# A change to a kernel

A Trainium2 kernel in raw Bass. Each change is traced through the code before it is run; then its result is given, and at the end why.

## The inputs

From the reference program:

~~~python
D_MODEL = 1024
BATCH = 1
SEQ = 256
DEPTH = 2
RMS_EPS = 1e-6
MASK_VALUE = -1e30
LB_FLOOR = 1e-20
ATT_DK = 64
ATT_HEADS = D_MODEL // (2 * ATT_DK)
ATT_DV = 2 * ATT_DK
ATT_QK_WIDTH = ATT_HEADS * 2 * ATT_DK
ATT_V_WIDTH = ATT_HEADS * ATT_DV
ATT_BLOCK = 128
POOL_WINDOWS = (2, 4, 8, 16)
POOL_GROUPS = 4
POOL_WIDTH = D_MODEL
POOL_GW = POOL_WIDTH // POOL_GROUPS
HGRN_DK = 128
HGRN_DV = 128
HGRN_HEADS = D_MODEL // HGRN_DV
HGRN_K_WIDTH = HGRN_HEADS * HGRN_DK
HGRN_V_WIDTH = HGRN_HEADS * HGRN_DV
HGRN_CHUNK = 64
N_BRANCHES = 3
IN_SIZES = (ATT_QK_WIDTH, ATT_QK_WIDTH, ATT_V_WIDTH, POOL_WIDTH,
            HGRN_K_WIDTH, HGRN_K_WIDTH, HGRN_V_WIDTH, HGRN_V_WIDTH, N_BRANCHES * D_MODEL)
IN_COLS = sum(IN_SIZES)
PEER_HEADS = 8
PEER_DQ = 256
PEER_DHALF = PEER_DQ // 2
PEER_NKEYS = 128
PEER_NEXPERTS = PEER_NKEYS * PEER_NKEYS
PEER_TOPK = 16
PEER_TOKEN_BLOCK = 128
kernel_name = "hybrid_diffattn_pool_hgrn2_peer_adaln"
_drawn_inputs = setup_inputs
def setup_inputs(seed: int = 0) -> dict:
    key = jax.random.key(seed)
    ks = jax.random.split(key, 19)
    D = D_MODEL
    def nrm(k, shape, scale):
        return jax.random.normal(k, shape, jnp.float32) * scale
    return {
        "x": nrm(ks[0], (BATCH, SEQ, D), 1.0),
        "c": nrm(ks[1], (BATCH, D), 1.0),
        "ada_w": nrm(ks[2], (DEPTH, D, 6 * D), 0.5 * D ** -0.5),
        "ada_b": nrm(ks[3], (DEPTH, 6 * D), 0.02),
        "norm_mix_g": 1.0 + nrm(ks[4], (DEPTH, D), 0.05),
        "w_in": nrm(ks[5], (DEPTH, D, IN_COLS), D ** -0.5),
        "diff_lambda": nrm(ks[6], (DEPTH, 4, ATT_DK), 0.1),
        "diff_subln_g": 1.0 + nrm(ks[7], (DEPTH, ATT_DV), 0.05),
        "pool_w": nrm(ks[8], (DEPTH, POOL_GROUPS, POOL_GW, POOL_GW), POOL_GW ** -0.5),
        "pool_scale": 1.0 + nrm(ks[9], (DEPTH, POOL_WIDTH), 0.05),
        "hgrn_lower_bounds": 1.0 + nrm(ks[10], (DEPTH, HGRN_K_WIDTH), 0.1),
        "hgrn_norm_g": 1.0 + nrm(ks[11], (DEPTH, HGRN_DV), 0.05),
        "w_out": nrm(ks[12], (DEPTH, D, D), D ** -0.5),
        "norm_ffn_g": 1.0 + nrm(ks[13], (DEPTH, D), 0.05),
        "peer_w_query": nrm(ks[14], (DEPTH, D, PEER_HEADS * PEER_DQ), D ** -0.5),
        "peer_sub_keys": nrm(ks[15], (DEPTH, 2, PEER_NKEYS, PEER_DHALF), PEER_DHALF ** -0.5),
        "peer_u": nrm(ks[16], (DEPTH, PEER_NEXPERTS, D), D ** -0.5),
        "peer_v": nrm(ks[17], (DEPTH, PEER_NEXPERTS, D), 1.0),
        "final_g": 1.0 + nrm(ks[18], (D,), 0.05),
    }
def setup_inputs(seed=0):
    import zlib
    import numpy as np
    out = dict(_drawn_inputs(seed))
    spreads = {}
    factors = {'hgrn_lower_bounds': 26.098}
    for name, (base, spread) in spreads.items():
        noise = np.random.default_rng([zlib.crc32(name.encode()), seed]).standard_normal(out[name].shape)
        drawn = base * np.exp(spread * noise) if base else spread * noise
        out[name] = __import__('jax').numpy.asarray(drawn.astype(out[name].dtype))
    for name, factor in factors.items():
        out[name] = (out[name] * factor).astype(out[name].dtype)
    return out
~~~

## The kernel

This version passes the check below. Parts that the changes do not touch are left out, as marked.

~~~python
import math
from contextlib import ExitStack
import concourse.bass as bass
from concourse import mybir
F32 = mybir.dt.float32
U32 = mybir.dt.uint32
U8 = mybir.dt.uint8
I32 = mybir.dt.int32
ALU = mybir.AluOpType
ACT = mybir.ActivationFunctionType
AX = mybir.AxisListType.X
P = 128
D = 1024
T = 256
NT = T // P
DEPTH = 2
KC = D // P
HEADS = 8
PAIRS = HEADS // 2
SECT = 11
AQ, AK, AV, PP, HQ, HF, HI, HG, ZA, ZP, ZR = range(SECT)
LEVELS = 7
CROSS = LEVELS
WINDOWS = (2, 4, 8, 16)
EPS = 1e-6
FLOOR = 1e-20
MASKED = -1e33
NEXP = 16384
TOPK = 16
GROUP = 4
GROUPS = TOPK // GROUP
HGROUPS = NT * GROUPS
LGROUPS = HEADS * HGROUPS
CH = 256
ADA_CHUNKS = 2 * D // CH
BLOCKS = (3, 2)
BLOCK0 = (0, 3 * HEADS)
BIG = 2.0 ** 32
LN_BIG = 32 * math.log(2.0)
B_Z = (0, 1, 2)
B_S0, B_S1, B_LA, B_LB, B_O = 3, 4, 5, 6, 7
B_Q, B_SC, B_ADA = 0, 1, (2, 3)
B_ACC = 4
B_WO = ((0, 1), (2, B_LB))
B_KEYS = B_S1
B_H = ((B_S0, B_LA), (B_S1, B_O))
UNITS = 6
MIX_CHAIN = tuple(150 + 2 * n for n in BLOCKS)
PEER_CHAIN = 99
def lambda_init(layer):
    return 0.8 - 0.6 * math.exp(-0.3 * layer)
def mixed(l):
    return (HEADS + 1) * l + 1
def dotted(l):
    return (LGROUPS + 1) * l + 1
def summed(l):
    return (LGROUPS + 4) * l + 4
class Chain:
    def __init__(self, eng, sem):
        self.eng, self.sem, self.base, self.n = eng, sem, 0, 0
    def __call__(self, ins):
        ins.then_inc(self.sem, 1)
        self.n += 1
    def sync(self):
        self.eng.wait_ge(self.sem, self.base + self.n)
def build(nc, x, c, ada_w, ada_b, norm_mix_g, w_in, diff_lambda, diff_subln_g, pool_w, pool_scale,
          hgrn_lower_bounds, hgrn_norm_g, w_out, norm_ffn_g, peer_w_query, peer_sub_keys,
          peer_u, peer_v, final_g, out):
    with ExitStack() as ctx:
        def sb(name, shape, dt=F32):
            return ctx.enter_context(nc.sbuf_tensor(name, shape, dt))
        def sem(name):
            return ctx.enter_context(nc.semaphore(name))
        PS = ctx.enter_context(nc.psum_tensor("PS", [P, 8, 512], F32))
        def bank(b):
            return PS[:, b, :]
        xs = sb("xs", [P, NT, D])
        tok = sb("tok", [P, NT, D])
        hT = sb("hT", [P, KC, T])
        ada = sb("ada", [P, 6, D])
        braw = sb("braw", [P, 2, 4, CH])
        gain = braw[:, 1].rearrange("p k n -> p (k n)")
        ones = sb("ones", [P, P])
        wbuf = [sb(f"wbuf{j}", [P, KC * SECT * P]) for j in range(2)]
        wz = [w[:].rearrange("p (k s n) -> p k s n", k=KC, s=SECT) for w in wbuf]
        wo_sb = wbuf[0][:, 0:KC * D].rearrange("p (k n) -> p k n", k=KC)
        ubuf = wbuf[0][:, 0:2 * GROUP * D].rearrange("p (b s d) -> p b s d", b=2, s=GROUP)
        vbuf = wbuf[1][:, 0:2 * GROUP * D].rearrange("p (b s d) -> p b s d", b=2, s=GROUP)
        ring = [sb(f"ring{j}", [P, KC * CH]) for j in range(2)]
        ringv = [r[:].rearrange("p (k n) -> p k n", k=KC) for r in ring]
        XD = ring[0][:].rearrange("p (l t) -> p l t", l=8)
        PW = 16 + T
        pt = [ring[1][:, i * 2 * PW:(i + 1) * 2 * PW].rearrange("p (h t) -> p h t", h=2) for i in range(2)]
        pooled = ring[1][:, 4 * PW:4 * PW + 2 * T].rearrange("p (h t) -> p h t", h=2)
        AT = ring[1][:, 4 * PW + 2 * T:4 * PW + 2 * T + 384].rearrange("p (b q) -> p b q", b=3)
        MSZ = 3328
        M = sb("M", [P, 2 * MSZ])
        firstv = ringv + [wbuf[1][:, i * KC * CH:(i + 1) * KC * CH].rearrange("p (k n) -> p k n", k=KC)
                          for i in range(2)]
        def mreg(j, off, n):
            return M[:, j * MSZ + off:j * MSZ + off + n]
        qk = [mreg(j, 0, 512).rearrange("p (a t) -> p a t", a=2) for j in range(2)]
        hq = [mreg(j, 512, 256) for j in range(2)]
        e3 = [mreg(j, 768, 768).rearrange("p (a t) -> p a t", a=3) for j in range(2)]
        e4 = [mreg(j, 1536, 1024).rearrange("p (t a n) -> p t a n", t=2, a=4) for j in range(2)]
        vg = [mreg(j, 2560, 512).rearrange("p (t a n) -> p t a n", t=2, a=2) for j in range(2)]
        av = [mreg(j, 3072, 256).rearrange("p (t n) -> p t n", t=2) for j in range(2)]
        cb = M[:, 0:1024].rearrange("p (k n) -> p k n", k=KC)
        diag = M[:, 1024:2048].rearrange("p (b s n) -> p b s n", b=2, s=GROUP)
        qT = M[:, 2048:2560].rearrange("p (a t) -> p a t", a=2)
# ... lines 111 to 123 left out
        AH = sb("AH", [P, 3, P])
# ... lines 125 to 146 left out
        lamr = sb("lamr", [P, 256])
        part = [sb("part", [P, CH])[:], lamr[:]]
        subg = sb("subg", [P, P])
        ng = sb("ng", [P, P])
# ... lines 151 to 171 left out
        gel = [sb(f"gel{b}", [P, GROUP]) for b in range(2)]
        s_par, s_x, s_bias, s_gain = sem("s_par"), sem("s_x"), sem("s_bias"), sem("s_gain")
        s_small, s_keys, s_wo, s_pw = sem("s_small"), sem("s_keys"), sem("s_wo"), sem("s_pw")
        s_w = [sem("s_w0"), sem("s_w1")]
# ... lines 176 to 192 left out
        s_chunk = sem("s_chunk")
        s_adaadd = sem("s_adaadd")
        s_gused = sem("s_gused")
        s_lamd, s_lame = sem("s_lamd"), sem("s_lame")
        s_smused = sem("s_smused")
        s_ms, s_rs = sem("s_ms"), sem("s_rs")
        s_tok = sem("s_tok")
        s_tp = sem("s_tp")
        s_hTa, s_hTd = sem("s_hTa"), sem("s_hTd")
        s_z, s_zev = sem("s_z"), sem("s_zev")
        s_F, s_ln = sem("s_F"), sem("s_ln")
        s_sc, s_mx, s_exp = sem("s_sc"), sem("s_mx"), sem("s_exp")
        s_D, s_E, s_X = sem("s_D"), sem("s_E"), sem("s_X")
        s_A, s_atp, s_at, s_avp = sem("s_A"), sem("s_atp"), sem("s_at"), sem("s_avp")
        s_lv, s_AH, s_op = sem("s_lv"), sem("s_AH"), sem("s_op")
        s_pooled, s_y = sem("s_pooled"), sem("s_y")
        s_mix = sem("s_mix")
        s_wod = sem("s_wod")
        s_q0, s_q0ev = sem("s_q0"), sem("s_q0ev")
        s_psc0 = sem("s_psc0")
        s_kt, s_kte = sem("s_kt"), sem("s_kte")
        s_qev, s_psc, s_scfree = sem("s_qev"), sem("s_psc"), sem("s_scfree")
        s_rmx, s_rexp, s_route = sem("s_rmx"), sem("s_rexp"), sem("s_route")
        s_dot, s_gel, s_diag, s_vacc = sem("s_dot"), sem("s_gel"), sem("s_diag"), sem("s_vacc")
        s_peer = sem("s_peer")
        s_fin = sem("s_fin")
        w_in_v = [w_in[l].rearrange("(k p) (s n) -> k p s n", p=P, s=SECT) for l in range(DEPTH)]
        ada_w_v = [ada_w[l].rearrange("(k p) n -> p k n", p=P) for l in range(DEPTH)]
        wq_v = [peer_w_query[l].rearrange("(k p) n -> p k n", p=P) for l in range(DEPTH)]
        u_rows = peer_u.rearrange("l e d -> (l e) d")
        v_rows = peer_v.rearrange("l e d -> (l e) d")
        WTAIL = range(-(-2 * GROUP * D // (SECT * P)), KC)
        def brow(v, n):
            return v.rearrange("(o n) -> o n", o=1).to_broadcast([P, n])
        def block_part(l, jm, p):
            return (jm * BLOCKS[l] + p) % 2
        def block_cols(m, p):
            return m * CH if p == 2 else m * (2 * CH) + (2 * D + p * CH)
        def apart(eng):
            eng.nop(nofuse=True)
        block = ctx.enter_context(nc.Block())
        @block.sync
        def _(sp):
            sp.dma_start(rows24[0:8, :], c.rearrange("o (k n) -> (o k) n", k=8)).then_inc(s_par, 16)
            sp.dma_start(rows24[8:24, :], hgrn_lower_bounds.rearrange("l (k n) -> (l k) n", k=8)
                         ).then_inc(s_par, 16)
            def load_small(l):
                sp.dma_start(lamr[:], brow(diff_lambda[l].rearrange("a n -> (a n)"), 256)).then_inc(s_small, 16)
                sp.dma_start(subg[:], brow(diff_subln_g[l], P)).then_inc(s_small, 16)
                sp.dma_start(ng[:], brow(hgrn_norm_g[l], P)).then_inc(s_small, 16)
            adaf = ada[:].rearrange("p a n -> p (a n)")
            def load_bias_row(l, lo, hi):
                sp.dma_start(adaf[0:1, lo:hi], ada_b[l:l + 1, lo:hi]).then_inc(s_bias, 16)
            def load_gain(v):
                sp.dma_start(gain, brow(v, D)).then_inc(s_gain, 16)
            def load_first(i):
                sp.dma_start(firstv[i % 4], ada_w_v[0][:, :, i * CH:(i + 1) * CH]).then_inc(s_r[i % 4], 16)
            def load_wq(l, h, j):
                sp.dma_start(ringv[j], wq_v[l][:, :, bass.ds(h * CH, CH)]).then_inc(s_r[j], 16)
            for i in range(4):
                load_first(i)
            sp.dma_start(adaf[:, 0:2 * D], brow(ada_b[0, 0:2 * D], 2 * D)).then_inc(s_bias, 16)
            sp.dma_start(xs[:], x[0].rearrange("(t p) d -> p t d", p=P)).then_inc(s_x, 16)
            for i in range(4, ADA_CHUNKS):
                sp.wait_ge(s_chunk, i - 3)
                load_first(i)
                if i == 4:
                    load_gain(norm_mix_g[0])
            load_small(0)
            load_bias_row(0, 2 * D, 6 * D)
            for l in range(DEPTH):
                def load_w(h, j, chunks=range(KC)):
                    for k in chunks:
                        sp.dma_start(wz[j][:, k], w_in_v[l][k][:, :, bass.ds(h * P, P)]).then_inc(s_w[j], 16)
                def load_pool(g):
                    sp.dma_start(pwt[:], pool_w[l, bass.ds(g, 1), :, :].rearrange("o (h p) d -> p (o h) d", p=P)
                                 ).then_inc(s_pw, 16)
                    sp.dma_start(psc[:].rearrange("p a n -> p (a n)"),
                                 pool_scale[l:l + 1, bass.ds(g * T, T)].to_broadcast([P, T])).then_inc(s_pw, 16)
                def load_blocks(m, first=False):
                    for p in range(BLOCKS[l]):
                        b = m * BLOCKS[l] + (BLOCK0[l] + p)
                        layer = l + 1 if p == 2 else l
                        cols = m * CH if p == 2 else m * (2 * CH) + (2 * D + p * CH)
                        for s in range(2):
                            if not (first and l == 0 and p == 0):
                                sp.wait_ge(s_bused, b * 2 + (s - 1))
                            sp.dma_start(braw[:, s], ada_w_v[layer][:, 4 * s:4 * s + 4, bass.ds(cols, CH)]
                                         ).then_inc(s_b[s], 16)
                if l == 0:
                    load_w(0, 0)
                    sp.wait_ge(s_chunk, ADA_CHUNKS)
                    load_w(1, 1)
                else:
                    load_w(0, 0, WTAIL)
                    load_w(1, 1, WTAIL)
                    sp.wait_ge(s_dot, dotted(l - 1) + LGROUPS)
                    load_w(0, 0, range(WTAIL[0]))
                    sp.wait_ge(s_vacc, summed(l - 1) + LGROUPS)
                    load_w(1, 1, range(WTAIL[0]))
                    sp.wait_ge(s_peer, l)
                    load_bias_row(l, 2 * D, 6 * D)
                load_pool(0)
                sp.wait_ge(s_gused, 2 * l + 1)
                if l == 0:
                    sp.wait_ge(s_tok, 1)
                    load_bias_row(1, 0, 2 * D)
                load_blocks(0, True)
                with sp.Fori(1, PAIRS) as g:
                    for j in range(2):
                        sp.wait_ge(s_z, UNITS * HEADS * l + (g * 2 + (j - 1)) * UNITS)
                        load_w(g * 2 + j, j)
                        load_blocks(g * 2 + (j - 1))
                    sp.wait_ge(s_mix, g * 2 + mixed(l))
                    load_pool(g)
                sp.wait_ge(s_z, UNITS * (HEADS * l + 7))
                sp.dma_start(wo_sb, w_out[l].rearrange("(k p) n -> p k n", p=P)).then_inc(s_wo, 16)
                load_blocks(HEADS - 1)
                sp.wait_ge(s_bused, 2 * (BLOCK0[l] + HEADS * BLOCKS[l]))
                load_gain(norm_ffn_g[l])
                sp.wait_ge(s_mix, mixed(l) + HEADS - 1)
                sp.dma_start(keys_raw, peer_sub_keys[l].rearrange("a k d -> k a d")).then_inc(s_keys, 16)
                sp.wait_ge(s_lv, HEADS * (l + 1))
                load_wq(l, 0, 0)
                sp.wait_ge(s_gused, 2 * l + 2)
                load_gain(norm_mix_g[l + 1] if l + 1 < DEPTH else final_g)
                if l + 1 < DEPTH:
                    load_small(l + 1)
                with sp.Fori(1, HEADS) as h:
                    sp.wait_ge(s_chunk, h + (ADA_CHUNKS + HEADS * l))
                    load_wq(l, h, 0)
            sp.wait_ge(s_fin, 1)
            sp.dma_start(out[0].rearrange("(t p) d -> p t d", p=P), tok[:]).then_inc(s_out, 16)
            sp.wait_ge(s_out, 16)
        @block.gpsimd
        def _(pool):
            pc = Chain(pool, s_pc)
            pc(nc.gpsimd.memset(ident[:], 0.0))
            pc.sync()
            nc.gpsimd.affine_select(out=ident[:], in_=ident[:], compare_op=ALU.not_equal, fill=1.0, base=0,
                                    pattern=[[-1, P]], channel_multiplier=1).then_inc(s_id, 1)
            pc(nc.gpsimd.memset(ones[:], 1.0))
            pc(nc.gpsimd.memset(pb[:], 0.0))
            pc(nc.gpsimd.memset(mhalf[:], -0.5))
            pc(nc.gpsimd.memset(resetr[:], 1.0))
            iscr = hT[:].rearrange("p k t -> p (k t)").bitcast(I32)
            pc(nc.gpsimd.iota(iscr[:, 0:384], pattern=[[1, 384]], base=-P, channel_multiplier=-1))
            pc(nc.gpsimd.iota(iscr[:, 384:400], pattern=[[1, 16]], base=0, channel_multiplier=0))
            fm = tok[:].rearrange("p t d -> p (t d)")[:, 0:LEVELS * P].rearrange("p (l n) -> p l n", l=LEVELS)
            pc(nc.gpsimd.memset(fm, 1.0))
            pc.sync()
            pc(nc.gpsimd.memset(resetr[:, 0:1], 0.0))
            pc(nc.gpsimd.memset(resetr[:, P:P + 1], 0.0))
            for i in range(LEVELS):
                m = 1 << i
                v = fm[:, i, :].rearrange("p (c b m) -> p c b m", c=2, m=m)
                nb = P // 2 // m
                pc.sync()
                pc(nc.gpsimd.affine_select(out=v, in_=v, compare_op=ALU.is_ge, fill=0.0, base=0,
                                           pattern=[[0, 2], [-2 * m, nb], [0, m]], channel_multiplier=1))
                pc.sync()
                last = nc.gpsimd.affine_select(out=v, in_=v, compare_op=ALU.is_ge, fill=0.0, base=m - 1,
                                               pattern=[[0, 2], [2 * m, nb], [0, m]], channel_multiplier=-1)
                if i < LEVELS - 1:
                    pc(last)
            last.then_inc(s_const, 1)
            pool.wait_ge(s_cstv, 1)
            for a in (0, 256):
                n = 256 if a == 0 else 128
                off = 0 if a == 0 else 128
                nc.gpsimd.affine_select(out=nd[:, a:a + n], in_=nd[:, a:a + n], compare_op=ALU.is_ge, fill=MASKED,
                                        base=P - off, pattern=[[-1, n]], channel_multiplier=1).then_inc(s_const, 1)
            def rsqrt(k, n, width, c=0):
                pool.wait_ge(s_ms, k + 1)
                apart(pool)
                pc(nc.gpsimd.tensor_scalar(rsb[:, c:c + n], ms[:, c:c + n], 1.0 / width, EPS, ALU.mult, ALU.add))
                pc.sync()
                nc.gpsimd.tensor_tensor(rs[:, c:c + n], rsb[:, c:c + n], mhalf[:, 0:n], ALU.pow).then_inc(s_rs, 1)
            NR = HEADS + 3
            for l in range(DEPTH):
# ... lines 373 to 376 left out
                def block_sums(m, jm, p, first=False):
                    b = m * BLOCKS[l] + (BLOCK0[l] + p)
                    o = part[block_part(l, jm, p)]
                    for s in range(2):
                        w = braw[:, s]
                        pool.wait_ge(s_b[s], b * 16 + 16)
                        pc(tt(w, w, cact[:, 4 * s:4 * s + 4].unsqueeze(2).to_broadcast([P, 4, CH]), ALU.mult))
                        pc.sync()
                        pc(tt(w[:, 0:2], w[:, 0:2], w[:, 2:4], ALU.add))
# ... lines 386 to 396 left out
                    pool.wait_ge(s_bused, b * 2 + 2)
                    tt(o[0:1, :], o[0:1, :], ada[:].rearrange("p a n -> p (a n)")[0:1, bass.ds(cols, CH)], ALU.add
                       ).then_inc(s_part, 1)
                def step(m, jm, more):
                    if BLOCKS[l] == 3:
                        block_sums(m, jm, 2)
                    rsqrt(m + (NR * l + 1), 4, P)
                    if more:
                        block_sums(m + 1, 1 - jm, 0)
                        block_sums(m + 1, 1 - jm, 1)
# ... lines 407 to 419 left out
                def gather_u(h, gi):
                    t, q = gi // GROUPS, gi % GROUPS
                    if q == 0:
                        pool.wait_ge(s_route, h * NT + (2 * HEADS * l + t + 1))
                    if l or gi or not isinstance(h, int) or h:
                        pool.wait_ge(s_dot, h * HGROUPS + (dotted(l) + gi - 1))
                    apart(pool)
                    for s in range(GROUP):
                        k = q * GROUP + s
                        nc.gpsimd.indirect_dma_start(
                            out=ubuf[:, gi % 2, s, :], out_offset=None, in_=u_rows,
                            in_offset=bass.IndirectOffsetOnAxis(ap=idx[t][:, k:k + 1], axis=0)).then_inc(s_u[gi % 2], 16)
                def gather_v(h, gi):
                    t, q = gi // GROUPS, gi % GROUPS
                    pool.wait_ge(s_vacc, h * HGROUPS + (summed(l) + gi - 1))
                    apart(pool)
                    for s in range(GROUP):
                        k = q * GROUP + s
                        nc.gpsimd.indirect_dma_start(
                            out=vbuf[:, gi % 2, s, :], out_offset=None, in_=v_rows,
                            in_offset=bass.IndirectOffsetOnAxis(ap=idx[t][:, k:k + 1], axis=0)).then_inc(s_v[gi % 2], 16)
                def head(h, more):
                    for gi in range(HGROUPS):
                        if gi + 1 < HGROUPS:
                            gather_u(h, gi + 1)
                        elif more:
                            gather_u(h + 1, 0)
                        gather_v(h, gi)
# ... lines 448 to 453 left out
        def _(act):
# ... lines 455 to 457 left out
            def evac_hT(l, n, b):
                act.wait_ge(s_tp, 12 * l + 4 * n + b + 1)
                nc.scalar.activation(hT[:, 2 * b:2 * b + 2, :].rearrange("p k t -> p (k t)"), bank(b),
                                     ACT.Copy).then_inc(s_hTa, 1)
            for l in range(DEPTH):
# ... lines 463 to 467 left out
                def unit_ready(n, u):
                    act.wait_ge(s_z, (n + H0) * UNITS + (u + 1))
# ... lines 470 to 510 left out
                    nc.scalar.activation(xf, xf, ACT.Exp).then_inc(s_E, 1)
                    if n is not None:
                        evac(n, jn, 1)
                        if jn == 0:
                            act.wait_ge(s_pooled, g + (PAIRS * l + 1))
                        evac(n, jn, 2)
                        for u in range(3, UNITS):
                            evac(n, jn, u)
                if l:
                    act.wait_ge(s_mix, mixed(l) - 1)
                for u in range(UNITS):
                    evac(0, 0, u)
                with act.Fori(0, PAIRS - 1) as g:
                    step(g * 2 + 1, g * 2, 0, g)
                    step(g * 2 + 2, g * 2 + 1, 1, g)
                step(HEADS - 1, HEADS - 2, 0, PAIRS - 1)
                step(None, HEADS - 1, 1, PAIRS - 1)
                act.wait_ge(s_kt, l + 1)
                nc.scalar.activation(keysT.rearrange("p a d -> p (a d)"), bank(B_KEYS)[:, 0:256],
                                     ACT.Copy).then_inc(s_kte, 1)
                evac_hT(l, 1, 3)
                for t in range(NT):
                    for i in range(2):
                        act.wait_ge(s_tp, 12 * l + 8 + 2 * t + i + 1)
                        nc.scalar.activation(hT[:, 4 * i:4 * i + 4, t * P:(t + 1) * P],
                                             bank(B_H[t][i]).rearrange("p (k n) -> p k n", k=4), ACT.Copy
                                             ).then_inc(s_hTa, 1)
                    if t == 0:
                        act.wait_ge(s_q0, l + 1)
                    else:
                        act.wait_ge(s_chunk, ADA_CHUNKS + HEADS * l + 1)
                    nc.scalar.activation(qT[:, :, t * P:(t + 1) * P],
                                         bank(2 * t)[:, 0:2 * P].rearrange("p (a n) -> p a n", a=2), ACT.Copy
                                         ).then_inc(s_q0ev if t == 0 else s_qev, 1)
                def q_evac(h):
                    act.wait_ge(s_chunk, h + (ADA_CHUNKS + HEADS * l + 1))
                    nc.scalar.activation(qT.rearrange("p a t -> p (a t)"), bank(B_Q), ACT.Copy).then_inc(s_qev, 1)
                def route_exp(h, t):
                    act.wait_ge(s_rmx, h * NT + (2 * HEADS * l + t + 1))
                    nc.scalar.activation(ge[:], ts[:], ACT.Exp, bias=rmx[:, 0:1],
                                         accum_out=rmx[:, 1:2]).then_inc(s_rexp, 1)
                def head(h, more):
                    for gi in range(HGROUPS):
                        act.wait_ge(s_dot, h * HGROUPS + (dotted(l) + gi + 1))
                        nc.scalar.activation(gel[gi % 2][:], dots[gi % 2][:], ACT.Gelu).then_inc(s_gel, 1)
                        if gi == 2:
                            route_exp(h, 1)
                            if more:
                                q_evac(h + 1)
                        if gi == GROUPS + 2 and more:
                            route_exp(h + 1, 0)
                route_exp(0, 0)
                with act.Fori(0, HEADS - 1) as h:
                    head(h, True)
                head(HEADS - 1, False)
        @block.tensor
        def _(pe):
            mm = nc.tensor.matmul
            pe.wait_ge(s_id, 1)
            pe.wait_ge(s_par, 32)
            nc.tensor.transpose(bank(B_Q)[:, 0:24], rows24[:], ident[0:24, 0:24]).then_inc(s_colps, 1)
            pe.wait_ge(s_cb, 1)
            for n in range(ADA_CHUNKS):
                pe.wait_ge(s_r[n % 4], 16 * (n // 4 + 1))
                if n >= 2:
                    pe.wait_ge(s_adaadd, n - 1)
                for k in range(KC):
                    i = mm(bank(B_ADA[n % 2])[:, 0:CH], cb[:, k, :], firstv[n % 4][:, k, :],
                           start=(k == 0), stop=(k == KC - 1))
                i.then_inc(s_chunk, 1)
            def transpose_tok(b):
                for k in (2 * b, 2 * b + 1):
                    for t in range(NT):
                        o = (k % 2) * T + t * P
                        i = nc.tensor.transpose(bank(b)[:, o:o + P], tok[:, t, k * P:(k + 1) * P], ident[:])
                i.then_inc(s_tp, 1)
            NR = HEADS + 3
            for l in range(DEPTH):
                H0 = HEADS * l
                pe.wait_ge(s_tok, 3 * l + 1)
                for b in range(4):
                    transpose_tok(b)
                pe.wait_ge(s_hTa, 10 * l + 2)
                pe.wait_ge(s_hTd, 2 * l + 2)
                def project(n, j, u):
                    b = bank(B_Z[u % 3])
                    if u == 0:
                        pe.wait_ge(s_w[j], (n - j) * (64) + (64 * H0 + 128))
                    if not (isinstance(n, int) and n == 0 and u < 3):
                        pe.wait_ge(s_zev, (n + H0) * UNITS + (u - 2))
                    elif l:
                        pe.wait_ge(s_zev, H0 * UNITS)
                    if u < 3:
                        for i, s in enumerate(((AQ, AK), (HQ, HF), (PP,))[u]):
                            for k in range(KC):
                                ins = mm(b[:, i * T:(i + 1) * T], wz[j][:, k, s, :], hT[:, k, :],
                                         start=(k == 0), stop=(k == KC - 1))
                    elif u in (3, 4):
                        t = u - 3
                        for k in range(KC):
                            ins = mm(b, hT[:, k, t * P:(t + 1) * P], wz[j][:, k, HI:ZP + 1, :],
                                     start=(k == 0), stop=(k == KC - 1))
                    else:
                        for t in range(NT):
                            for k in range(KC):
                                ins = mm(b[:, t * 256:(t + 1) * 256], hT[:, k, t * P:(t + 1) * P],
                                         wz[j][:, k, AV:ZR + 1:ZR - AV, :], start=(k == 0), stop=(k == KC - 1))
                    ins.then_inc(s_z, 1)
                def out_proj(t, hf, chunks):
                    for k in chunks:
                        i = mm(bank(B_WO[t][hf]), hT[:, k, t * P:(t + 1) * P], wo_sb[:, k, hf * 512:(hf + 1) * 512],
                               start=(k == 0), stop=(k == KC - 1))
                    return i
                def step(n, m, jm, g):
                    jn = 1 - jm
                    one = H0 + 1
                    def block_total(p, dst):
                        pe.wait_ge(s_part, m * BLOCKS[l] + (BLOCK0[l] + p + 1))
                        mm(dst, ones[:], part[block_part(l, jm, p)], start=True, stop=True).then_inc(s_pused, 1)
                    def proj(u):
                        if n is not None:
                            project(n, jn, u)
                        elif u == 0:
                            pe.wait_ge(s_zev, UNITS * (H0 + HEADS))
                            pe.wait_ge(s_mix, mixed(l) + HEADS - 2)
                            for b in range(3):
                                transpose_tok(b)
                        elif u == 1:
                            pe.wait_ge(s_hTa, 10 * l + 5)
                            pe.wait_ge(s_wo, 16 * (l + 1))
                            out_proj(0, 0, range(KC - 2))
                            out_proj(0, 1, range(KC - 2))
# ... lines 643 to 647 left out
                    for a, b in enumerate((B_S0, B_S1)):
                        r = slice(64 * a, 64 * a + 64)
                        mm(bank(b)[:, 0:256], qk[jm][r, 0, P:T], qk[jm][r, 1, :], start=True, stop=True)
                        i = mm(bank(b)[:, 256:384], qk[jm][r, 0, 0:P], qk[jm][r, 1, 0:P], start=True, stop=True)
                    i.then_inc(s_sc, 1)
                    proj(1)
                    proj(2)
                    pe.wait_ge(s_X, m + one)
                    for lv in range(LEVELS + 1):
                        if lv == CROSS:
                            i = mm(bank(B_LB)[:, 384:512], XD[:, lv, 0:P], XD[:, lv, P:T], start=True, stop=True)
                            continue
                        b, o = (B_LA, lv * P) if lv < 4 else (B_LB, (lv - 4) * P)
                        for ck in range(2):
                            right = XD[:, lv, ck * P:(ck + 1) * P].rearrange(
                                "p (b w m) -> p b w m", w=2, m=1 << lv)[:, :, 1, :]
                            mm(bank(b)[:, o + 64 * ck:o + 64 * ck + 64], XD[:, lv, ck * P:(ck + 1) * P], right,
                               start=True, stop=True)
                    for ck in range(2):
                        i = mm(bank(B_O)[:, ck * P:(ck + 1) * P], kk[:, ck * P:(ck + 1) * P],
                               hq[jm][:, ck * P:(ck + 1) * P], start=True, stop=True)
                    i.then_inc(s_lv, 1)
# ... lines 670 to 675 left out
                    pe.wait_ge(s_at, m + one)
                    mm(bank(B_S1)[:, 0:P], AT[:, 2, :], av[jm][:, 0, :], start=True, stop=True)
                    mm(bank(B_S1)[:, P:2 * P], AT[:, 0, :], av[jm][:, 0, :], start=True, stop=False)
                    mm(bank(B_S1)[:, P:2 * P], AT[:, 1, :], av[jm][:, 1, :], start=False, stop=True
                       ).then_inc(s_avp, 1)
                    proj(4)
                    pe.wait_ge(s_AH, m + one)
                    block_total(1, bank(B_O)[:, 256:512])
                    if BLOCKS[l] == 3:
                        block_total(2, bank(B_LB)[:, 0:256])
                    mm(bank(B_O)[:, 0:P], AH[:, 0, :], vg[jm][:, 0, 0, :], start=True, stop=True)
                    mm(bank(B_O)[:, P:2 * P], AH[:, 1, :], vg[jm][:, 1, 0, :], start=True, stop=False)
                    mm(bank(B_O)[:, P:2 * P], AH[:, 2, :], vg[jm][:, 0, 0, :], start=False, stop=True
                       ).then_inc(s_op, 1)
                    if jm == 1:
                        pe.wait_ge(s_pooled, g + (PAIRS * l + 1))
                        pe.wait_ge(s_pw, g * 32 + (32 * PAIRS * l + 32))
                        for t in range(NT):
                            for hf in range(2):
                                i = mm(bank(B_LA)[:, t * T:(t + 1) * T], pooled[:, hf, t * P:(t + 1) * P],
                                       pwt[:, hf, :], start=(hf == 0), stop=(hf == 1))
                        i.then_inc(s_y, 1)
# ... lines 698 to 718 left out
                for t in range(NT):
# ... lines 720 to 730 left out
                    for a in range(2):
                        for k in range(KC):
                            i = mm(bank(2 * t)[:, a * P:(a + 1) * P], ringv[0][:, k, a * P:(a + 1) * P],
                                   hT[:, k, t * P:(t + 1) * P], start=(k == 0), stop=(k == KC - 1))
                    i.then_inc(s_q0 if t == 0 else s_chunk, 1)
                    if t == 0:
                        pe.wait_ge(s_q0ev, l + 1)
                        pe.wait_ge(s_kte, l + 1)
                        for a in range(2):
                            i = mm(bank(B_SC)[:, a * P:(a + 1) * P], qT[:, a, 0:P], keysT[:, a, :], start=True, stop=True)
                        i.then_inc(s_psc0, 1)
                def queries(h):
                    pe.wait_ge(s_r[0], h * 16 + 16 * (ADA_CHUNKS // 4 + HEADS * l + 1))
                    for a in range(2):
                        for k in range(KC):
                            i = mm(bank(B_Q)[:, a * T:(a + 1) * T], ringv[0][:, k, a * P:(a + 1) * P], hT[:, k, :],
                                   start=(k == 0), stop=(k == KC - 1))
                    i.then_inc(s_chunk, 1)
                def key_scores(h):
                    pe.wait_ge(s_qev, h + (HEADS * l + 1))
                    pe.wait_ge(s_scfree, h + HEADS * l)
                    for t in range(NT):
                        for a in range(2):
                            o = (t * 2 + a) * P
                            i = mm(bank(B_SC)[:, o:o + P], qT[:, a, t * P:(t + 1) * P], keysT[:, a, :],
                                   start=True, stop=True)
                    i.then_inc(s_psc, 1)
                def expert_sum(h, gi, last=False):
                    t = gi // GROUPS
                    pe.wait_ge(s_diag, h * HGROUPS + (LGROUPS * l + gi + 1))
                    pe.wait_ge(s_v[gi % 2], h * (16 * HGROUPS * GROUP // 2)
                               + 64 * (LGROUPS // 2 * l + gi // 2 + 1))
                    for s in range(GROUP):
                        for hf in range(2):
                            i = mm(bank(B_ACC + 2 * t + hf), diag[:, gi % 2, s, :],
                                   vbuf[:, gi % 2, s, hf * 512:(hf + 1) * 512], start=False,
                                   stop=(last and s == GROUP - 1), skip_group_check=True)
                    i.then_inc(s_vacc, 1)
                def head(h, more):
                    for gi in range(HGROUPS):
                        if more and gi == 3:
                            key_scores(h + 1)
                        expert_sum(h, gi, not more and gi % GROUPS == GROUPS - 1)
                        if more and gi == 2:
                            queries(h + 1)
                pe.wait_ge(s_cb, l + 2)
                for b in range(4):
                    i = mm(bank(B_ACC + b), diag[:, 1, GROUP - 1, :], hT[:, 0:2, :], start=True, stop=False,
                           skip_group_check=True)
                    i.then_inc(s_vacc, 1)
                pe.wait_ge(s_qev, HEADS * l + 1)
                pe.wait_ge(s_rmx, 2 * HEADS * l + 1)
                for a in range(2):
                    i = mm(bank(B_SC)[:, (2 + a) * P:(3 + a) * P], qT[:, a, P:T], keysT[:, a, :], start=True, stop=True)
                i.then_inc(s_psc, 1)
                with pe.Fori(0, HEADS - 1) as h:
# ... lines 787 to 789 left out
        def _(dve):
            v = nc.vector
            ch = Chain(dve, s_vc)
            def copy(o, i):
                return v.tensor_copy(o, i)
            def sts(o, a, s1, s2, op0, op1):
                return v.tensor_scalar(o, a, s1, s2, op0, op1)
            def stt(o, a, s, b, op0, op1):
                return v.scalar_tensor_tensor(out=o, in0=a, scalar=s, in1=b, op0=op0, op1=op1)
            def dot(o, a, b, acc):
                return v.tensor_tensor_reduce(out=o, in0=a, in1=b, scale=1.0, scalar=0.0, op0=ALU.mult,
                                              op1=ALU.add, accum_out=acc)
            def mean_squares(tiles):
                for t in tiles:
                    i = dot(tok[:, t, :], xs[:, t, :], xs[:, t, :], ms[:, t:t + 1])
                    if t != tiles[-1]:
                        ch(i)
                i.then_inc(s_ms, 1)
            for h in range(HEADS):
                ch(v.memset(slopes[:, h:h + 1], 2.0 ** -(h + 1)))
            ch(v.memset(pm[:], 0.0))
            ch.sync()
            for g in range(4):
                ch(v.memset(pm[:, g, 0:g + 1], 1.0))
                ch(v.memset(rw[:, g:g + 1], 1.0 / WINDOWS[g]))
            dve.wait_ge(s_colps, 1)
            ch(copy(col[:], bank(B_Q)[:, 0:24]))
            ch.sync()
            ch(v.tensor_tensor(small[:, 32:40], col[:, 8:16], col[:, 16:24], ALU.max))
            ch.sync()
            ch(v.tensor_tensor(small[:, 8:16], col[:, 8:16], small[:, 32:40], ALU.subtract))
            v.tensor_tensor(small[:, 16:24], col[:, 16:24], small[:, 32:40], ALU.subtract).then_inc(s_pcol, 1)
            dve.wait_ge(s_pexp, 1)
            ch(sts(small[:, 0:8], small[:, 0:8], 1.0, None, ALU.add, ALU.bypass))
            ch(v.tensor_tensor(small[:, 32:40], lbp[:, 0, :], lbp[:, 1, :], ALU.add))
            ch.sync()
            ch(v.reciprocal(small[:, 0:8], small[:, 0:8]))
            ch(v.reciprocal(small[:, 32:40], small[:, 32:40]))
            ch.sync()
            ch(v.tensor_tensor(cact[:], col[:, 0:8], small[:, 0:8], ALU.mult))
            ch(v.tensor_tensor(lbp[:], lbp[:], small[:, 32:40].unsqueeze(1).to_broadcast([P, 2, 8]), ALU.mult))
            ch.sync()
            copy(cb, cact[:].unsqueeze(2).to_broadcast([P, KC, P])).then_inc(s_cb, 1)
            ch(v.tensor_tensor(lbp[:, 1, :], lbp[:, 0, :], lbp[:, 1, :], ALU.add))
            ch.sync()
            ch(v.tensor_tensor(lbp[:, 1, :], lbp[:, 1, :], lbp[:, 0, :], ALU.subtract))
            ch.sync()
            ch(v.memset(lbp[:, 0, :], 0.0))
            ch.sync()
            ch(sts(lbm[:], lbp[:], FLOOR, None, ALU.max, ALU.bypass))
            ch(sts(oml[:], lbp[:], -1.0, 1.0, ALU.mult, ALU.add))
            ch.sync()
            ch(v.tensor_tensor(dlt[:], lbm[:], lbp[:], ALU.subtract))
            dve.wait_ge(s_id, 1)
            dve.wait_ge(s_const, 1)
            iscr = hT[:].rearrange("p k t -> p (k t)").bitcast(I32)
            fm = tok[:].rearrange("p t d -> p (t d)")[:, 0:LEVELS * P].rearrange("p (l n) -> p l n", l=LEVELS)
            ch(copy(lmask[:], fm))
            ch(copy(iota16[:], iscr[:, 384:400]))
            ch(copy(nd[:, 256:384], iscr[:, 128:256]))
            copy(nd[:, 0:256], iscr[:, 0:256]).then_inc(s_cstv, 1)
            ch.sync()
            for g in range(4):
                ch(sts(rc16[:, g, :], iota16[:], 1.0, float(WINDOWS[g]), ALU.add, ALU.min))
            ch.sync()
            ch(v.reciprocal(rc16[:], rc16[:]))
            dve.wait_ge(s_x, 16)
            ch.sync()
            mean_squares((0, 1))
            def add_ada(r, b, col0):
                dve.wait_ge(s_chunk, r + 1)
                a = ada[:].rearrange("p a n -> p (a n)")[:, bass.ds(col0, CH)]
                v.tensor_tensor(a, bank(b)[:, 0:CH], a, ALU.add).then_inc(s_adaadd, 1)
            dve.wait_ge(s_bias, 16)
            for i in range(ADA_CHUNKS):
                add_ada(i, B_ADA[i % 2], i * CH)
            def fold_gain(n, sc):
                dve.wait_ge(s_gain, 16 * (n + 1))
                ch.sync()
                stt(ada[:, sc, :], ada[:, sc, :], 1.0, gain, ALU.add, ALU.mult).then_inc(s_gused, 1)
            def normed(n, k, sh, sc, tiles):
                dve.wait_ge(s_rs, k + 1)
                dve.wait_ge(s_gused, n + 1)
                for t in tiles:
                    ch(stt(tok[:, t, :], xs[:, t, :], rs[:, t:t + 1], ada[:, sc, :], ALU.mult, ALU.mult))
                ch.sync()
                for t in tiles:
                    i = v.tensor_tensor(tok[:, t, :], tok[:, t, :], ada[:, sh, :], ALU.add)
                    if t != tiles[-1]:
                        ch(i)
                i.then_inc(s_tok, 1)
            def evac_hT(l):
                for b in (2, 3):
                    dve.wait_ge(s_tp, 12 * l + b + 1)
                    copy(hT[:, 2 * b:2 * b + 2, :].rearrange("p k t -> p (k t)"), bank(b)).then_inc(s_hTd, 1)
            NR = HEADS + 3
            dve.wait_ge(s_const, 3)
            dve.wait_ge(s_adaadd, ADA_CHUNKS)
            for l in range(DEPTH):
                H0 = HEADS * l
                dve.wait_ge(s_small, 48 * (l + 1))
                ch(dot(lamr[:, 0:64], lamr[:, 0:64], lamr[:, 64:128], small[:, 24:25]))
                dot(lamr[:, 128:192], lamr[:, 128:192], lamr[:, 192:256], small[:, 25:26]).then_inc(s_lamd, 1)
                dve.wait_ge(s_lame, l + 1)
                ch(stt(lamn[:], small[:, 27:28], -lambda_init(l), small[:, 26:27], ALU.add, ALU.subtract))
                sts(subg[:], subg[:], 1.0 - lambda_init(l), None, ALU.mult, ALU.bypass).then_inc(s_mix, 1)
                fold_gain(2 * l, 1)
                if l:
                    mean_squares((0, 1))
                normed(2 * l, NR * l, 0, 1, (0, 1))
                evac_hT(l)
                def lview(a, lv, ck2=True):
                    return a.rearrange("p (b w m) -> p b w m", w=2, m=1 << lv)
                def block_out(h, p, src):
                    ch(copy(ada[:].rearrange("p a n -> p (a n)")[:, bass.ds(block_cols(h, p), CH)], src))
                def forget(h, j):
                    dve.wait_ge(s_zev, h * UNITS + (H0 * UNITS + 2))
                    e = e3[j].rearrange("p a t -> p (a t)")
                    ch(sts(e, e, 1.0, None, ALU.add, ALU.bypass))
                    ch.sync()
                    ch(v.reciprocal(e, e))
                    ch.sync()
                    ch(sts(XD[:, 2, :], e3[j][:, 1, :], oml[:, l, bass.ds(h, 1)], lbm[:, l, bass.ds(h, 1)], ALU.mult, ALU.add))
                    ch(sts(kk[:], e3[j][:, 2, :], oml[:, l, bass.ds(h, 1)], dlt[:, l, bass.ds(h, 1)], ALU.mult, ALU.subtract))
                    ch(v.tensor_tensor(hq[j], hq[j], e3[j][:, 0, :], ALU.mult))
                    ch.sync()
                    ch(sts(XD[:, 1, :], XD[:, 2, :], 1.0 / BIG, BIG, ALU.is_lt, ALU.mult))
                    ch.sync()
                    stt(XD[:, 0, :], XD[:, 1, :], 1.0, XD[:, 2, :], ALU.add, ALU.mult).then_inc(s_F, 1)
                def gates(h, j, g):
                    dve.wait_ge(s_zev, h * UNITS + (H0 * UNITS + 6))
                    e = e4[j].rearrange("p t a n -> p (t a n)")
                    ch(sts(e, e, 1.0, None, ALU.add, ALU.bypass))
                    ch.sync()
                    ch(v.reciprocal(e, e))
                    ch.sync()
                    if j == 0:
                        dve.wait_ge(s_pw, g * 32 + (32 * PAIRS * l + 32))
                    ch(v.tensor_tensor(spair[:, :, j, :], e4[j][:, :, 2, :],
                                       psc[:, j:j + 1, :].to_broadcast([P, 2, P]), ALU.mult))
# ... lines 930 to 1063 left out
                for t in range(NT):
# ... lines 1065 to 1070 left out
                    ch.sync()
                    mean_squares((t,))
                    normed(2 * l + 1, NR * l + HEADS + 1 + t, 3, 4, (t,))
                dve.wait_ge(s_tok, 3 * l + 3)
                v.memset(dots[1][:], 0.0).then_inc(s_dot, 1)
                v.memset(diag[:, 1, GROUP - 1, :], 0.0).then_inc(s_cb, 1)
                def top8(vals, ids, src):
                    apart(dve)
                    ch(v.max(out=vals, in_=src))
                    ch.sync()
                    apart(dve)
                    ch(v.max_index(ids, vals, src))
                def top16(vals, ids, src, scratch, freed=None):
                    top8(vals[:, 0:8], ids[:, 0:8], src)
                    i = v.match_replace(out=scratch, in_to_replace=vals[:, 0:8], in_values=src, imm_value=-3.4e38)
                    if freed is None:
                        ch(i)
                        ch.sync()
                    else:
                        i.then_inc(s_scfree, 1)
                        dve.wait_ge(s_scfree, freed)
                    top8(vals[:, 8:16], ids[:, 8:16], scratch)
                def route_half(h, t, a, first=False):
                    if first:
                        dve.wait_ge(s_psc0, l + 1)
                    elif a == 0:
                        dve.wait_ge(s_psc, h + (HEADS * l + 1))
                    o = (t * 2 + a) * P
                    top16(sv[:, a, :], iu[:, a, :], bank(B_SC)[:, o:o + P], wk,
                          h + (HEADS * l + 1) if t == 1 and a == 1 else None)
                def route_pairs(h, t):
# ... lines 1102 to 1124 left out
                def route_end(h, t, first=False):
                    if not first:
                        dve.wait_ge(s_vacc, h * HGROUPS + (summed(l) + (t - 1) * GROUPS))
                    sts(idx[t][:], idfl[:], float(NEXP * l), None, ALU.add, ALU.bypass).then_inc(s_route, 1)
                    dve.wait_ge(s_rexp, h * NT + (2 * HEADS * l + t + 1))
                    ch(v.reciprocal(rmx[:, 1:2], rmx[:, 1:2]))
                    ch.sync()
                    ch(sts(gate[t][:], ge[:], rmx[:, 1:2], None, ALU.mult, ALU.bypass))
                def dot_group(h, gi):
                    t = gi // GROUPS
                    dve.wait_ge(s_u[gi % 2], h * (16 * HGROUPS * GROUP // 2) + 64 * (LGROUPS // 2 * l + gi // 2 + 1))
                    for s in range(GROUP):
                        u = ubuf[:, gi % 2, s, :]
                        i = dot(u, u, tok[:, t, :], dots[gi % 2][:, s:s + 1])
                        if s < GROUP - 1:
                            ch(i)
                    i.then_inc(s_dot, 1)
                def diag_group(h, gi):
                    t, q = gi // GROUPS, gi % GROUPS
                    dve.wait_ge(s_gel, h * HGROUPS + (LGROUPS * l + gi + 1))
                    dve.wait_ge(s_vacc, h * HGROUPS + (summed(l) + gi - 1))
                    for s in range(GROUP):
                        k = q * GROUP + s
                        i = sts(diag[:, gi % 2, s, :], ident[:], gel[gi % 2][:, s:s + 1], gate[t][:, k:k + 1],
                                ALU.mult, ALU.mult)
                        if s < GROUP - 1:
                            ch(i)
                    i.then_inc(s_diag, 1)
# ... lines 1153 to 1193 left out
_INS = ["x", "c", "ada_w", "ada_b", "norm_mix_g", "w_in", "diff_lambda", "diff_subln_g", "pool_w", "pool_scale",
        "hgrn_lower_bounds", "hgrn_norm_g", "w_out", "norm_ffn_g", "peer_w_query", "peer_sub_keys",
        "peer_u", "peer_v", "final_g"]
def kernel(**inputs):
# ... lines 1198 to 1202 left out
    for name in _INS:
        a = np.ascontiguousarray(inputs[name])
        arrays[f"in_{name}"] = a
        args.append(nc.dram_tensor(f"in_{name}", a.shape, mybir.dt.from_np(a.dtype), kind="ExternalInput").ap())
    args.append(nc.dram_tensor("out_0", (1, T, D), F32, kind="ExternalOutput").ap())
# ... lines 1208 to 1210 left out
~~~

## The check

Each version is built for the chip and then run in the instruction-level simulator with its race detector on. The run must end, and the outputs must be finite and agree with the reference within bounds. A version can fail by a data race, a semaphore race, a deadlock, NaN or inf, wrong values, a read of memory that it has not written, or a refusal by the build. The simulator fills memory that was never written with NaN and refuses most reads of bytes that still belong to an earlier tile. The race detector takes semaphore waits and drains, with what follows from them, as order. Queue order serves between TensorE's matmuls and transposes, except in the row-tile case below; on another engine it does not order a compute instruction's write after an earlier compute instruction's read, whatever the distance. It also counts as data races, when nothing orders them, two engines on one PSUM bank and 32-partition quadrant, reads included; two matmuls from different row tiles of one tiling mode into one bank and quadrant; and two Pool instructions in which different Q7 cores both read or both write the same 16 partitions, the cores being counted from each operand's start partition. A wait on an engine's compute instruction covers its earlier compute instructions. Most reads of SBUF or PSUM bytes last written under another tensor's name are refused, padding included.

## Change 1, to the kernel above

~~~diff
--- before.py
+++ after.py
@@ -39,7 +39,7 @@
 LN_BIG = 32 * math.log(2.0)
 B_Z = (0, 1, 2)
 B_S0, B_S1, B_LA, B_LB, B_O = 3, 4, 5, 6, 7
-B_Q, B_SC, B_ADA = 0, 1, (2, 3)
+B_Q, B_SC, B_ADA = 0, 1, (2, 3, 4, 5)
 B_ACC = 4
 B_WO = ((0, 1), (2, B_LB))
 B_KEYS = B_S1
@@ -572,10 +572,10 @@
             pe.wait_ge(s_cb, 1)
             for n in range(ADA_CHUNKS):
                 pe.wait_ge(s_r[n % 4], 16 * (n // 4 + 1))
-                if n >= 2:
-                    pe.wait_ge(s_adaadd, n - 1)
+                if n >= 4:
+                    pe.wait_ge(s_adaadd, n - 3)
                 for k in range(KC):
-                    i = mm(bank(B_ADA[n % 2])[:, 0:CH], cb[:, k, :], firstv[n % 4][:, k, :],
+                    i = mm(bank(B_ADA[n % 4])[:, 0:CH], cb[:, k, :], firstv[n % 4][:, k, :],
                            start=(k == 0), stop=(k == KC - 1))
                 i.then_inc(s_chunk, 1)
             def transpose_tok(b):
@@ -853,16 +853,17 @@
                 ch(sts(rc16[:, g, :], iota16[:], 1.0, float(WINDOWS[g]), ALU.add, ALU.min))
             ch.sync()
             ch(v.reciprocal(rc16[:], rc16[:]))
-            dve.wait_ge(s_x, 16)
-            ch.sync()
-            mean_squares((0, 1))
             def add_ada(r, b, col0):
                 dve.wait_ge(s_chunk, r + 1)
                 a = ada[:].rearrange("p a n -> p (a n)")[:, bass.ds(col0, CH)]
                 v.tensor_tensor(a, bank(b)[:, 0:CH], a, ALU.add).then_inc(s_adaadd, 1)
             dve.wait_ge(s_bias, 16)
             for i in range(ADA_CHUNKS):
-                add_ada(i, B_ADA[i % 2], i * CH)
+                add_ada(i, B_ADA[i % 4], i * CH)
+                if i == 3:
+                    dve.wait_ge(s_x, 16)
+                    ch.sync()
+                    mean_squares((0, 1))
             def fold_gain(n, sc):
                 dve.wait_ge(s_gain, 16 * (n + 1))
                 ch.sync()
~~~

### Trace

1. The hunks in order.
   - Hunk 1: `B_ADA` grows from banks (2, 3) to (2, 3, 4, 5). This touches PSUM banks 4 and 5, which are also `B_S1`, `B_LA` and `B_ACC`.
   - Hunk 2: the PE prologue waits for `s_adaadd` from n = 4 instead of n = 2, with value n-3 instead of n-1, and picks its bank by n % 4.
   - Hunk 3: the Vector prologue moves `dve.wait_ge(s_x, 16)`, `ch.sync()` and `mean_squares((0, 1))` from before the additions to after addition 3. `add_ada` picks its bank by i % 4.

2. Bank reuse in the prologue. `ADA_CHUNKS` is 2*1024/256 = 8.
   - PE: n = 0..3 write banks 2, 3, 4, 5 with no wait on Vector. n = 4 waits `s_adaadd` >= 1 and writes bank 2; n = 7 waits >= 4 and writes bank 5.
   - Vector: addition i waits `s_chunk` >= i+1 and reads bank B_ADA[i % 4].
   - Does n = 4 overwrite bank 2 while addition 0 reads it? Addition 0 is the first increment of `s_adaadd`, so the wait for 1 closes it; likewise n = 7 against addition 3 by the wait for 4.
   - At any moment PE and Vector hold different banks, since Vector reads a bank only after that chunk's `s_chunk` increment.

3. Banks 4 and 5 against other users. Bank 0 is the only other bank that the printed prologue lines use, for the `rows24` transpose. Later users of 4 and 5 come after PE's `pe.wait_ge(s_tok, 3 * l + 1)`. That increment comes from `normed`, which follows `dve.wait_ge(s_adaadd, ADA_CHUNKS)` on Vector, so all eight reads are complete by then. Each chunk's first matmul has `start=(k == 0)`, so nothing old in the banks is added.

4. The moved `mean_squares`. It writes `tok`, where `fm` lies, and reads `xs`. The earlier reader is `ch(copy(lmask[:], fm))`. The moved `ch.sync()` still stands directly before the dots and waits for all chained instructions, the copy included. `s_x` is still waited on before `xs` is read. The moved block needs `s_chunk` to reach 4 first, and chunks 0..3 need only `s_r` and `s_cb`, so no cycle arises there. Chunk 4 needs addition 0, which precedes the block.

5. The weight buffers. `load_first(i)` for i = 4..7 waits `s_chunk` >= i-3, so `firstv[i % 4]` has been read by chunk i-4 before it is overwritten. On `s_r[0]`, the second DMA (i = 4) is issued after `s_chunk` >= 1, and chunk 0 came after PE's own wait for 16. Each such semaphore has one DMA in flight at a time, as before.

6. What did the removed early waits order besides the banks? Before the change, chunk 2 waited `s_adaadd` >= 1 and chunk 3 waited >= 2. Addition 0 follows `dve.wait_ge(s_bias, 16)` on Vector. So `s_chunk` >= 3 used to imply that this `s_bias` wait had already passed. After the change chunks 0..3 have no such wait, and `s_chunk` can reach 4 with Vector still standing at `s_bias`. Does any line lean on that?

7. The SP queue, followed with numbers. It issues loads 0..3, then `sp.dma_start(adaf[:, 0:2 * D], brow(ada_b[0, 0:2 * D], 2 * D)).then_inc(s_bias, 16)`, then `xs`. In its loop:
   - i = 4 waits `s_chunk` >= 1;
   - i = 5 waits >= 2;
   - i = 6 waits >= 3;
   - i = 7 waits >= 4.

   Then it issues `load_small(0)` and `load_bias_row(0, 2 * D, 6 * D)`, which ends in another `.then_inc(s_bias, 16)`. The last wait before that second `s_bias` DMA is `s_chunk` >= 4.

8. Question: is the second increment ordered after Vector's wait for 16? In the earlier code `s_chunk` >= 4 required chunk 3, which required `s_adaadd` >= 2, which came after the wait. In the changed code the chain is: chunk 3 needs `s_r[3]` >= 16 (load 3), `s_cb` and the earlier PE work. `s_cb` comes from Vector's `copy(cb, ...)`, which precedes the `s_bias` wait in Vector's order, and so says nothing about it. No wait of SP up to this point concerns `s_bias`, `s_adaadd` or `s_x`.

9. Could the order of the DMA queue stand in? Both bias DMAs come from SP. The Trainium skill, DMA: Bandwidth & Descriptors, says that completion is not FIFO per issuing engine. It also says that with two DMAs in flight on one semaphore, the later one's early increments can fill the count before the earlier has landed. The second DMA is a one-partition row, so some of its 16 may arrive at once, as the sequencer itself writes those of unused engines. The first is a 128-partition broadcast of 2048 columns. With both in flight, a value of 16 on `s_bias` can be made of increments from either. The wait `s_bias` >= 16 is therefore met by different increments.

10. The data behind it: on such a schedule addition 0 reads `ada` columns 0..255 for its bias before the broadcast has landed, so a data race on `ada` can follow. That is a consequence of the semaphore fault. The second DMA writes only row 0, columns 2D to 6D, apart from the additions' columns 0 to 2D, so it makes no memory conflict of its own.

11. Other semaphores near the same point.
    - `s_gain`: `load_gain` at i = 4 is its first use, and the next waits for `s_bused`.
    - `s_small`: three DMAs, all counted by the wait for 48, and the next set is issued late.
    - `s_x`: one DMA.
    - The third `s_bias` DMA, `load_bias_row(1, 0, 2 * D)`, sits behind `s_gused` and `s_tok`, which follow all additions.

    Only the second `s_bias` DMA lost its order.

12. Weighing. Bank reuse, the moved dots and the weight buffers are each closed by a wait. The remaining fault is structural: no wait orders SP's second `s_bias` increment after Vector's wait for 16, whatever the timing. A detector that counts only waits and drains as order has no path between them. A possible read of unlanded bias bytes ranks behind it, since it needs an unlucky schedule. The forecast is a semaphore race on `s_bias`.

Verdict before the run: it fails with a semaphore race (chance of passing: 7 in 100).

### Result

The version failed with a semaphore race.

~~~text
SemaphoreRace: SP (I-72) increments semaphore 102:s_bias from 16 to 32 and is not ordered after DVE (I-5021)'s wait for it >= 16, which can be met by SP (I-58) (incremented it to 16) and also by this update: on hardware the wait may pass after either.
~~~

## Trying a fix

Steps 7 and 8 found it. SP (I-58) is the broadcast bias load, SP (I-72) is `load_bias_row(0, 2 * D, 6 * D)`, and DVE (I-5021) is the wait for 16. A repair needs SP to wait for an event after that wait; addition 0's `s_adaadd` increment supplies one.

~~~diff
--- before.py
+++ after.py
@@ -260,4 +260,5 @@
                     load_gain(norm_mix_g[0])
             load_small(0)
+            sp.wait_ge(s_adaadd, 1)
             load_bias_row(0, 2 * D, 6 * D)
             for l in range(DEPTH):
~~~

Addition 0 stands behind Vector's wait for 16, so its increment orders the second bias load after that wait. No cycle arises: addition 0 needs chunk 0 and the broadcast, both issued earlier by SP. Vector's later increments of `s_adaadd` follow the counted one. The four banks and the moved dots stay as the change made them. The remaining risk is a second fault in left-out lines that the first one hid; it looks small. Chance of passing: 93 in 100.

The patched version passed the check.

The pass confirms that one edge from addition 0 to SP's second bias load is enough for the checker; the patched version was not run on a chip. The patch cures the fault and keeps the four banks and the moved dots. With it, `load_bias_row(0, 2 * D, 6 * D)` and `load_w(0, 0)` wait for addition 0, as they did before the change. A repair did not have to use an event after Vector's wait: by the rule below, a wait of SP for `s_bias` >= 16 before the second load would give an order as well.

## Why change 1 failed

The rule behind the message, for a `>=` wait: an increment that the wait does not count, but that could also help to meet it in place of those it counts, needs an order after that wait, or after the increments that it counted. In the kernel above, chunk 3's `pe.wait_ge(s_adaadd, n - 1)` gave that order at second hand, because `s_adaadd` rises only behind Vector's `dve.wait_ge(s_bias, 16)`.

A chip can be harmed too. The Trainium skill, DMA: Bandwidth & Descriptors, says that stale data was seen on trn2 with two DMAs in flight on one semaphore. Here addition 0 could then read `ada` before the bias lands (not run on a chip).

The trace in hindsight. The forecast was right, and by the real cause. Step 6 decided it, by asking what the removed early waits ordered besides the banks; steps 7 and 8 closed it with SP's last wait, `s_chunk` >= 4. The lines that steps 6 to 8 turn on are printed. The fault does not need step 9's remark on unused engines. The result bears out step 8: the checker found no order either. The stale read of step 10 was not shown by any run; the patched version excludes it, since the second `s_bias` DMA is issued only after addition 0, so Vector's wait for 16 can be met by the broadcast alone.

To carry over. When a change relaxes a wait that paces one engine, list which other queues drew an order from it at second hand; in particular, check whether the increment of a second DMA on a shared semaphore is still ordered after the wait for the first, or after the increments that this wait counted.
